# A change to a kernel

A Trainium2 kernel in raw Bass. Each change is traced through the code before it is run; then its result is given, and at the end why.

## The inputs

From the reference program:

~~~python
D_MODEL = 2048
BATCH = 1
SEQ = 256
DEPTH = 1
DN_HEADS = 16
DN_DK = 128
DN_DV = 128
DN_CONV = 4
DN_CHUNK = 64
DN_QK = DN_HEADS * DN_DK
DN_V = DN_HEADS * DN_DV
DA_HEADS = 16
DA_HEAD_DIM = 64
DA_V_DIM = 2 * DA_HEAD_DIM
DA_QK = DA_HEADS * 2 * DA_HEAD_DIM
DA_V = DA_HEADS * DA_V_DIM
Q_BLOCK = 128
D_FF = -(-8 * D_MODEL // (3 * 256)) * 256
DEEPNORM_ALPHA = (2 * DEPTH) ** 0.25
DEEPNORM_BETA = (8 * DEPTH) ** -0.25
LN_EPS = 1e-5
RMS_EPS = 1e-6
IN_SIZES = (DN_QK, DN_QK, DN_V, DN_V, DN_HEADS, DN_HEADS, DA_QK, DA_QK, DA_V, D_MODEL, D_MODEL)
D_IN = sum(IN_SIZES)
kernel_name = 'hybrid_gdn_diffattn_alibi_deepnorm'
_drawn_inputs = setup_inputs
def setup_inputs(seed: int = 0) -> dict:
    key = jax.random.key(seed)
    ks = jax.random.split(key, 16)
    f32 = jnp.float32
    bounds = _partition_bounds()
    def dense(k, shape, fan_in, gain=1.0):
        return jax.random.normal(k, shape, f32) * (gain * fan_in ** -0.5)
    col_scale = np.ones((D_IN,), np.float32)
    col_scale[bounds[2]:bounds[3]] = DEEPNORM_BETA
    col_scale[bounds[8]:bounds[9]] = DEEPNORM_BETA
    x = jax.random.normal(ks[0], (BATCH, SEQ, D_MODEL), f32)
    w_in = dense(ks[1], (DEPTH, D_MODEL, D_IN), D_MODEL) * jnp.asarray(col_scale)
    conv_w = dense(ks[2], (DEPTH, DN_CONV, 2 * DN_QK + DN_V), DN_CONV)
    a_log = jnp.log(jax.random.uniform(ks[3], (DEPTH, DN_HEADS), f32, 1.0, 16.0))
    dt = jnp.exp(jax.random.uniform(ks[4], (DEPTH, DN_HEADS), f32, math.log(1e-3), math.log(1e-1)))
    dt_bias = dt + jnp.log(-jnp.expm1(-dt))
    dn_norm_w = 1.0 + 0.02 * jax.random.normal(ks[5], (DEPTH, DN_DV), f32)
    da_lambda = 0.1 * jax.random.normal(ks[6], (DEPTH, 4, DA_HEAD_DIM), f32)
    da_norm_w = 1.0 + 0.02 * jax.random.normal(ks[7], (DEPTH, DA_V_DIM), f32)
    w_branch_a = dense(ks[8], (DEPTH, DN_V, D_MODEL), DN_V, DEEPNORM_BETA)
    w_branch_b = dense(ks[9], (DEPTH, DA_V, D_MODEL), DA_V, DEEPNORM_BETA)
    w_out = dense(ks[10], (DEPTH, D_MODEL, D_MODEL), D_MODEL, DEEPNORM_BETA)
    ln_g = 1.0 + 0.02 * jax.random.normal(ks[11], (DEPTH, 2, D_MODEL), f32)
    ln_b = 0.02 * jax.random.normal(ks[12], (DEPTH, 2, D_MODEL), f32)
    w_gate = dense(ks[13], (DEPTH, D_MODEL, D_FF), D_MODEL, DEEPNORM_BETA)
    w_up = dense(ks[14], (DEPTH, D_MODEL, D_FF), D_MODEL, DEEPNORM_BETA)
    w_down = dense(ks[15], (DEPTH, D_FF, D_MODEL), D_FF, DEEPNORM_BETA)
    return {'x': x, 'w_in': w_in, 'conv_w': conv_w, 'a_log': a_log, 'dt_bias': dt_bias,
            'dn_norm_w': dn_norm_w, 'da_lambda': da_lambda, 'da_norm_w': da_norm_w,
            'w_branch_a': w_branch_a, 'w_branch_b': w_branch_b, 'w_out': w_out,
            'ln_g': ln_g, 'ln_b': ln_b, 'w_gate': w_gate, 'w_up': w_up, 'w_down': w_down}
def setup_inputs(seed=0):
    import zlib
    import numpy as np
    out = dict(_drawn_inputs(seed))
    spreads = {}
    factors = {'a_log': 3.048, 'dn_norm_w': 8.0, 'da_lambda': 3.354, 'da_norm_w': 8.0}
    for name, (base, spread) in spreads.items():
        noise = np.random.default_rng([zlib.crc32(name.encode()), seed]).standard_normal(out[name].shape)
        drawn = base * np.exp(spread * noise) if base else spread * noise
        out[name] = __import__('jax').numpy.asarray(drawn.astype(out[name].dtype))
    for name, factor in factors.items():
        out[name] = (out[name] * factor).astype(out[name].dtype)
    return out
~~~

## The kernel

This version passes the check below. Parts that the changes do not touch are left out, as marked.

~~~python
import math
from contextlib import ExitStack
import numpy as np
import concourse.bass as bass
from concourse import mybir
F32 = mybir.dt.float32
I32 = mybir.dt.int32
F32R = mybir.dt.float32r
ALU = mybir.AluOpType
ACT = mybir.ActivationFunctionType
X = mybir.AxisListType.X
P = 128
D = 2048
SEQ = 256
TOK = SEQ // P
KC = D // P
HEADS = 16
HB = 4
NB = HEADS // HB
CH = 64
SB = 32
CONV = 4
D_FF = -(-8 * D // (3 * 256)) * 256
NG = 512
# ... lines 25 to 37 left out
MASK = (17, 18)
SCAN = 1
TURN = range(1, 7)
TURN_HI = 8
# ... lines 42 to 48 stand in the diff
GROWN = len(GROW)
OFF_P, OFF_T = 22, 23
TPG = KC // TK
RING = 4
# ... lines 53 to 80 left out
SC = {"beta": (0, 8), "eg": (8, 16), "tail": (16, 24), "gc": (24, 32)}
# ... lines 82 to 85 left out
def build(nc, xT, xrow, weights, w_ab, consts, early, params, lam_in, ln_in, out):
    ctx = ExitStack()
    def sb(name, shape, dt=F32):
        return ctx.enter_context(nc.sbuf_tensor(name, shape, dt))
    def sem(name):
        return ctx.enter_context(nc.semaphore(name))
    with ctx:
        act_x = sb("act_x", [P, 2, KC, SEQ], F32R)
        act_a = sb("act_a", [P, 2, KC, SEQ], F32R)
# ... lines 95 to 101 stand in the diff
        TTf = tmp("TTf", [P, 8, P])
        T = tmp("T", [P, 8, CH])
        Pm = tmp("Pm", [P, 8, CH])
        Tc = tmp("Tc", [P, 8, SB])
        Pc = tmp("Pc", [P, 8, SB])
        masks = tmp("masks", [P, 7, SB])
        vr = tmp("vr", [P, 2, HB, P])
# ... lines 109 to 115 stand in the diff
        dn.close()
        act_b = sb("act_b", [P, 2, KC, SEQ], F32R)
        gates = sb("gates", [P, 2, TOK, D])
        y = gates[:, 0]
# ... lines 120 to 148 left out
        turned = soft[:, 0:4 * SEQ].rearrange("p (c s) -> p c s", c=4)
# ... lines 150 to 154 left out
        B = [ctx.enter_context(nc.psum_tensor(f"B{i}", [P, NG], F32)) for i in range(4)]
        def c(name):
            a, b = CONST[name]
            return cst[:, a:b]
        def s_(name):
            a, b = SC[name]
            return cur[:, a:b]
# ... lines 162 to 167 stand in the diff
            if kind:
                return rawT[:, h, :]
            return B[h // 2][:, h % 2 * SEQ:(h % 2 + 1) * SEQ]
        def bc(ap, n):
            return ap.unsqueeze(2).broadcast_to([P, ap.shape[1], n])
# ... lines 173 to 176 left out
            return dsm[:, a:b]
        def by_body(ap):
            return ap.rearrange("p (j h) -> p j h", h=HB)
        def flat(ap):
# ... lines 181 to 187 stand in the diff
        warm = flat(TTf[:, :, :])
        centre, sums = (flat(QKT[:, :, :])[:, i * P:(i + 1) * P] for i in range(2))
        vtok = flat(kT[:, :, :]).rearrange("p (a q x) -> p a q x", a=4, x=SB)
        turn_v, turn_o, turn_c = (nc.dram_tensor(n, (4, SB, 4, 8 * SB), F32).ap() for n in ("turn_v", "turn_o", "turn_c"))
        moved = flat(qT[:, :, :]).rearrange("p (a q i) -> p a q i", a=4, i=SB)
        rawT = flat(vda[:, :, :]).rearrange("p (h s) -> p h s", h=HB)
        turn_q, turn_w = (nc.dram_tensor(n, (4, SB, 4, 8 * SB), F32).ap() for n in ("turn_q", "turn_w"))
        turn_p = nc.dram_tensor("turn_p", (4, SB, 4, 3 * SB), F32).ap()
        def landed(buf):
            return flat(buf[:, :, :]).rearrange("p (a q x) -> p a q x", a=4, x=SB)
        def last_four(jj):
            return isinstance(jj, int) and jj == NB - 1
# ... lines 200 to 244 left out
        q_kept, q_full, p_kept, p_full, w_kept, w_full = (sem(n) for n in "q_kept q_full p_kept p_full w_kept w_full".split())
        ln_full = sem("ln_full")
        lnT_full = sem("lnT_full")
        xres_full = [sem("xres_full0"), sem("xres_full1")]
        xres_used = sem("xres_used")
        out_full = sem("out_full")
# ... lines 251 to 261 stand in the diff
        N = {n: sem(n) for n in once + counted}
        class Chain:
            def __init__(self, eng, sm_, base=0):
                self.eng, self.sem, self.base, self.n = eng, sm_, base, 0
# ... lines 266 to 273 left out
        def by_block(dst):
# ... lines 275 to 305 left out
        def _(sp):
# ... lines 307 to 354 left out
            sp.wait_ge(N["dve_x1"], 8)
            sp.dma_start(lnp, ln_in[1]).then_inc(ln_full, 16)
            for i in range(8):
                t, cq = divmod(i, 4)
                sp.wait_ge(N["dve_x1"], 8 + i + 1)
# ... lines 360 to 363 left out
        def _(pe):
            def mm(o, l, r, start=True, stop=True):
                return nc.tensor.matmul(o, l, r, start=start, stop=stop)
# ... lines 367 to 407 left out
            def prologue(s):
# ... lines 409 to 428 left out
                if s == 8:
# ... lines 430 to 432 left out
                    mm(B[3][:, 64:96], centre, g_all[:, :]).then_inc(N["pe_sc0"], 1)
                if s == 9:
                    pe.wait_ge(N["act_gc"], 1)
                    nc.tensor.transpose(B[3][0:SB, P:2 * P], pz[:, 1, :], ident).then_inc(N["pe_gT"], 1)
# ... lines 437 to 443 left out
            def dn_conv(j, s):
# ... lines 445 to 448 left out
                if half == 0 and j:
                    pe.wait_ge(N["act_sqq"], 1 + j)
                for i in range(2):
                    for t in range(TOK):
                        h = 2 * half + i
                        last = nc.tensor.transpose(conv_in(0, h)[:, t * P:(t + 1) * P],
                                                   hraw[:, t, h * P:(h + 1) * P], ident)
# ... lines 456 to 459 left out
                return slice(q * SB, (q + 1) * SB)
            def dn_build(j, s):
                if s == 13:
# ... lines 463 to 480 stand in the diff
                    pe.wait_ge(N["dve_x"], 1 + GROWN * j + k + 1)
                    waits_end()
                    for i in range(8):
                        for q in range(4):
                            a = sub(q)
                            last = mm(B8[1][a, i, f0:f1], Pc[a, i, :], Pm[a, i, f0:f1])
                    last.then_inc(N["pe_x"], 1)
                if s == OFF_P:
                    pe.wait_ge(N["dve_t"], 1 + 2 * j + 1)
                    waits_end()
                    for i in range(8):
                        for q in (0, 2):
                            last = mm(C8[2][sub(q + 1), i, :], AT[sub(q), i, sub(q + 1)], Tc[sub(q), i, :])
                    last.then_inc(N["pe_p"], 1)
                if s == OFF_T:
                    pe.wait_ge(N["dve_p"], 1 + j + 1)
# ... lines 497 to 501 left out
                    last.then_inc(N["pe_t"], 1)
                if s == 25:
                    pe.wait_ge(N["dve_t"], 1 + 2 * (j + 1))
                    pe.wait_ge(N["act_tt"], 1 + j + 1)
                    waits_end()
                    for i in range(HB):
                        mm(B8[1][CH:P, i, :], AT[0:CH, i, CH:P], T[0:CH, i, :])
                        last = mm(B8[1][0:CH, HB + i, :], AT[0:CH, HB + i, CH:P], T[0:CH, HB + i, :])
                    last.then_inc(N["pe_p21"], 1)
                if s == 26:
                    pe.wait_ge(N["act_p21"], 1 + j + 1)
                    waits_end()
                    for i in range(HB):
                        mm(B8[2][0:CH, i, :], Pm[CH:P, i, :], TTf[CH:P, i, CH:P])
                        last = mm(B8[1][0:CH, i, :], Pm[0:CH, HB + i, :], Pm[0:CH, i, :])
                    last.then_inc(N["pe_x21"], 1)
# ... lines 518 to 527 stand in the diff
                    pe.wait_ge(N["dve_v"], 1 + 2 * j + 1)
                    for h in range(HB):
                        last = mm(B4[1][:, h, :], TTf[:, h, :], vr[:, 0, h, :])
# ... lines 531 to 537 stand in the diff
                    for h in range(HB):
                        last = mm(B4[3][:, h, :], QKT[:, h, :], vn[:, 0, h, :])
# ... lines 540 to 563 stand in the diff
                    pe.wait_ge(N["dve_oh"], 1 + 2 * j + t + 1)
                    for h in range(HB):
                        last = nc.tensor.transpose(B4[2 + t][:, h, :], od[:, t, h, :], ident)
                    last.then_inc(N["pe_oT"], 1)
            def da_mix(j, s):
                for h, s0 in enumerate(HEAD_SLOTS):
                    if s == PV_SLOTS[h]:
# ... lines 571 to 573 left out
                        o = B[3 if h % 2 == 0 else 0]
                        mm(o[:, 0:P], pT[:, 0:P], vda[:, 0, h * P:(h + 1) * P])
                        mm(o[:, P:2 * P], pT[:, P:2 * P], vda[:, 0, h * P:(h + 1) * P], True, False)
# ... lines 577 to 619 left out
            def first_up(n, g):
                pe.wait_ge(evac[0], g)
                for t in range(TOK):
                    for f in range(TPG):
                        if f % 2 == 0:
                            pe.wait_ge(N["dve_x1T"], 4 * t + f // 2 + 1)
# ... lines 626 to 648 left out
            def turn_x1(t, cq):
                i = 4 * t + cq
                pe.wait_ge(N["act_xn"], i + 1)
                if i >= 4:
                    pe.wait_ge(N["x1f"], i - 3)
# ... lines 654 to 656 left out
                last.then_inc(N["pe_x1T"], 1)
            for i in range(4):
# ... lines 659 to 666 left out
                else:
# ... lines 668 to 670 left out
                    end.then_inc(N["pe_y"], 1)
# ... lines 672 to 678 left out
            def down(piece, n, g, tiles, buf, cnt, place):
                pe.wait_ge(N["dve_mT"], 1 + cnt - 1)
                for i in range(4):
                    pe.wait_ge(evac[i % 2], g + i // 2)
                    if piece == 2 and i == 3:
                        for t in range(TOK):
                            for q in range(tiles):
# ... lines 686 to 689 left out
                                elif q == tiles - 1:
                                    end.then_inc(N["pe_y"], 1)
# ... lines 692 to 700 left out
        def _(act):
            def copy(o, i, scale=1.0):
                return nc.scalar.activation(o, i, ACT.Copy, scale=scale)
            def split(n, s):
                if isinstance(n, int) and n + s + AHEAD >= N_TILES:
                    return
                rounds, r = divmod(s + AHEAD, RING)
                act.wait_ge(raw_full[r], (16 // RING) * n + 16 * (rounds + 1))
                act.wait_ge(tile_used, n + s)
                copy(whi[:, r], raw[:, r]).then_inc(hi_done, 1)
# ... lines 711 to 731 left out
            def prologue(s):
# ... lines 733 to 736 left out
                if s == 5:
# ... lines 738 to 749 left out
                    last.then_inc(N["act_beta"], 1)
# ... lines 751 to 753 left out
                if s == 9:
# ... lines 755 to 767 left out
                    last.then_inc(N["act_gc"], 1)
                    act.wait_ge(N["pe_gT"], 1)
                    copy(sums[0:SB, :], B[3][0:SB, P:2 * P]).then_inc(N["act_gT"], 1)
                    act.wait_ge(N["act_gT"], 1)
# ... lines 772 to 775 left out
            def sums_in(j):
                act.wait_ge(N["dve_qk"], 1 + 2 * j)
# ... lines 778 to 783 left out
            def dn_evac(n, i, j):
# ... lines 785 to 789 left out
                elif i < 3:
# ... lines 791 to 801 left out
                    act.dma_start(turn_c.rearrange("a x b c -> (a x) (b c)"), flat(hraw[:, :, :])).then_inc(c_kept, 16)
                else:
                    act.wait_ge(N["dve_oh"], 1 + 2 * j)
                    rows_out(1, lambda t: zs[:, t, :], ACT.Silu)
            def dn_conv(j, s):
                for kind, slots in enumerate(CONV_SLOTS):
                    if s in slots:
                        half = slots.index(s)
                        if kind == 0:
                            act.wait_ge(N["pe_conv"], 1 + 2 * j + half + 1)
                        else:
                            act.wait_ge(N["dve_raw"], 1 + 2 * j + kind)
                        if half == 0:
                            act.wait_ge(N[("pe_ks", "dve_vS", "pe_qtok")[kind]], 1 + j)
# ... lines 816 to 829 stand in the diff
                    act.wait_ge(N["dve_g"], 1 + j + 1)
                for i in range(8 // parts * part, 8 // parts * (part + 1)):
                    last = nc.scalar.activation(decm[:, i, :], decm[:, i, :], ACT.Relu, bias=gcur[:, i:i + 1], scale=-1.0)
                if part == parts - 1:
                    last.then_inc(N["act_past"], 1)
            def decay(j):
# ... lines 836 to 842 stand in the diff
                    if s == DECAY[-1]:
                        decay(j)
                if s == 13 and isinstance(j, int):
                    past(j, 0, 1)
                if s == 13:
                    act.wait_ge(N["pe_ktok"], 1 + j + 1)
                    act.wait_ge(N["dve_oh"], 1 + 2 * j)
# ... lines 850 to 856 stand in the diff
                    decay(j)
                if s == 24:
                    act.wait_ge(N["dve_t"], 1 + 2 * j + 1)
# ... lines 860 to 865 left out
                    last.then_inc(N["act_tt"], 1)
                    silu(j, 1)
                if s == 25:
                    act.wait_ge(N["dve_t"], 1 + 2 * (j + 1))
                    act.wait_ge(N["act_tt"], 1 + j + 1)
# ... lines 871 to 885 left out
            def v_moves(j, s):
                if s == V_BLOCKS + 1:
                    act.wait_ge(N["dve_vS"], 1 + j + 1)
# ... lines 889 to 896 left out
            def dn_scan(j, s, alone=False):
# ... lines 898 to 901 left out
                if s == 1:
                    act.wait_ge(N["pe_so"], 1 + 2 * j + 1)
                    copy(S[:, :, :], B4[2]).then_inc(N["act_s"], 1)
# ... lines 905 to 917 stand in the diff
                    copy(hi(act_a, HB * j, HB, t * P, (t + 1) * P), B4[2 + t]).then_inc(N["act_oT"], 1)
            def body(n, evac_fn, mixes=()):
                for s in range(BODY):
                    split(n, s)
# ... lines 922 to 1034 left out
            def gates_late(s):
                if 24 <= s < 30:
# ... lines 1037 to 1041 left out
                    nc.scalar.activation(g, g, ACT.Sigmoid).then_inc(N["act_sig"], 1)
            body(N_GB, gb_evac, [lambda s: da_mix(NB - 1, s), lambda s: oa_moves(NB - 2, s), oa_last, gates_late])
            def turn_rows(n, place):
                buf, k = place
                act.wait_ge(N["pe_mT"], 1 + n + 1)
                for t in range(TOK):
                    copy(hi(buf, k, 4, t * P, (t + 1) * P), B4[t]).then_inc(N["act_mT"], 1)
# ... lines 1049 to 1063 left out
            def normalize(i, t, cq):
                act.wait_ge(N["act_var"], TOK * i + t + 1)
                yv = y[:, t, cq * NG:(cq + 1) * NG]
                nc.scalar.activation(yv, yv, ACT.Identity, bias=sm[:, 60 + t:61 + t], scale=sm[:, 58 + t:59 + t]
                                     ).then_inc(N["act_xn"], 1)
            def gain_x1(t, cq):
                i = 4 * t + cq
                act.wait_ge(N["pe_x1T"], i + 1)
                if i == 0:
                    act.wait_ge(N["dve_lnT"], 1)
                if i >= 4:
                    act.wait_ge(N["dve_x1T"], i - 3)
                    act.wait_ge(N["x1f"], i)
# ... lines 1077 to 1080 left out
                last.then_inc(N["x1f"], 1)
            def round_x1(t, cq):
                i = 4 * t + cq
                act.wait_ge(N["x1f"], i + 1)
                copy(act_a[:, 0, 4 * cq:4 * cq + 4, t * P:(t + 1) * P], xf[i % 4]).then_inc(N["act_x1T"], 1)
# ... lines 1086 to 1121 left out
            def up(n, g, cnt, place, cq=None):
                first = isinstance(n, int) and n == N_FFN
                for s in range(TPG - 1 if first else 0, 2 * TPG):
# ... lines 1125 to 1128 left out
                    if s == TPG - 1:
                        act.wait_ge(tile_used, n + TPG)
                        act.wait_ge(N["dve_m"], 1 + cnt)
                        if first:
                            act.wait_ge(N["dve_x1T"], 8)
# ... lines 1134 to 1149 left out
            for t in range(TOK):
                act.wait_ge(N["dve_var"], t + 1)
                nc.scalar.activation(sm[:, 58 + t:59 + t], sm[:, 56 + t:57 + t], ACT.Sqrt).then_inc(N["act_root"], 1)
        @block.gpsimd
        def _(pool):
# ... lines 1155 to 1157 left out
            ch = Chain(pool, N["pool_chain"], 1)
# ... lines 1159 to 1203 left out
        def _(dve):
            V = nc.vector
            def tt(o, a, b, op):
                return V.tensor_tensor(o, a, b, op)
# ... lines 1208 to 1215 left out
            def split(n, s):
                if isinstance(n, int) and n + s + AHEAD >= N_TILES:
                    return
                r = (s + AHEAD) % RING
                dve.wait_ge(hi_done, n + s + AHEAD + 1)
                dve.wait_ge(tile_used, n + s)
                tt(wlo[:, r], raw[:, r], whi[:, r], ALU.subtract).then_inc(lo_done, 1)
# ... lines 1223 to 1247 left out
            def prologue(s):
                if s == 0:
                    x_in(4)
                    dve.wait_ge(N["act_ab2"], 1)
                    tt(w_ab2[:, :, 2 * HEADS:4 * HEADS], w_first, w_ab2[:, :, 0:2 * HEADS], ALU.subtract
# ... lines 1253 to 1258 stand in the diff
                    m0, e0, i0 = (CONST[n][0] for n in ("pairs", "eye", "incl"))
                    levels = cst[:, m0:m0 + 6 * CH].rearrange("p (m c) -> p m c", c=CH)
                    for q in range(4):
                        a, f = slice(q * SB, (q + 1) * SB), q % 2 * SB
# ... lines 1263 to 1266 left out
                if s == 4:
                    a0 = CONST["negdist"][0]
                    pro(ts(c("same"), cst[:, a0:a0 + P], -1e9, ALU.is_ge))
                    pro(tt(c("after"), c("same"), ident, ALU.subtract))
# ... lines 1271 to 1299 left out
                if s == 6:
                    dve.wait_ge(N["act_beta"], 1)
# ... lines 1302 to 1304 left out
                if s == 10:
                    dve.wait_ge(N["act_gc"], 1)
# ... lines 1307 to 1309 left out
            def g_next(j):
                dve.wait_ge(N["act_decay"], 1 + j)
                V.tensor_copy(gcur[:, :].unsqueeze(1), scal[:, bass.ds(j, 1), NCUR:NCUR + 8]).then_inc(N["dve_g"], 1)
            def dn_conv(j, s):
# ... lines 1314 to 1324 left out
                for kind, slots in enumerate(CONV_SLOTS):
                    if s not in slots:
                        continue
                    half = slots.index(s)
                    link = Chain(dve, N["conv_chain"], 1 + CONV_LINKS * j + 2 * (2 * kind + half))
                    dve.wait_ge(N["act_tap"], 1 + 6 * j + 2 * kind + half + 1)
                    for back in range(1, CONV):
# ... lines 1332 to 1338 stand in the diff
                        else:
                            link(ins)
            def v_scaled(j, t):
                tt(vr[:, t].rearrange("p h (a x) -> p h a x", x=SB), by_source(vtok).rearrange("p (h t) a x -> p h t a x", t=TOK)[:, :, t],
                   d_("rinv")[:, HB * t:HB * (t + 1)].unsqueeze(2).unsqueeze(3).broadcast_to([P, HB, 4, SB]), ALU.mult
                   ).then_inc(N["dve_v"], 1)
            def dn_build(j, s, ch):
                if s == 12:
                    ch(V.tensor_copy(cur[:, :].unsqueeze(1), scal[:, bass.ds(j, 1), 0:NCUR]))
                if s == 1 and not isinstance(j, int):
# ... lines 1349 to 1355 stand in the diff
                    ch(tt(d_("e"), d_("e"), s_("beta"), ALU.mult))
                    seed(d_("rk"), d_("ss")).then_inc(N["dve_ss"], 1)
                if s == 14:
                    dve.wait_ge(N["act_decay"], 1 + j + 1)
# ... lines 1360 to 1368 stand in the diff
                        a = slice(q * SB, (q + 1) * SB)
                        last = tt(WT[a], AT[a, :, a], rep(masks[:, 1, :], 8)[a], ALU.mult)
                    ch(last)
                    ch(tt(Tc[:, :, :], WT, rep(masks[:, 0, :], 8), ALU.mult))
                    V.transpose(flat(Pc[:, :, :]), flat(Tc[:, :, :])).then_inc(N["dve_x"], 1)
                    ch(tt(TT, rep(masks[:, 6, :], 8), Tc[:, :, :], ALU.subtract))
                if s in GROW:
                    k = GROW[s]
                    dve.wait_ge(N["pe_x"], 1 + GROWN * j + k + 1)
                    if k == GROWN - 1:
                        ch(tt(TT, TT, B8[1][:, :, 0:SB], ALU.subtract))
                        V.transpose(Tc[:, :, :], TT).then_inc(N["dve_t"], 1)
                    else:
# ... lines 1382 to 1386 left out
                        tt(Pc[:, :, :], Tc[:, :, :], rep(masks[:, k + 2, :], 8), ALU.mult).then_inc(N["dve_x"], 1)
                if s in MASK:
                    i = MASK.index(s)
                    ch(tt(decm[:, 4 * i:4 * i + 4, :], decm[:, 4 * i:4 * i + 4, :], rep(c("same"), 4), ALU.mult))
                if s == OFF_P:
                    dve.wait_ge(N["pe_p"], 1 + j + 1)
                    V.tensor_copy(Pc[:, :, :], C8[2]).then_inc(N["dve_p"], 1)
                if s == OFF_T:
                    dve.wait_ge(N["pe_t"], 1 + j + 1)
# ... lines 1396 to 1398 left out
                    ch(ins)
                    V.transpose(T[SB:CH, :, 0:SB], TTf[0:SB, :, SB:CH]).then_inc(N["dve_t"], 1)
                if s == V_BLOCKS:
                    dve.wait_ge(N["act_silu"], 1 + 3 * j + 2)
# ... lines 1403 to 1409 stand in the diff
            def dn_scan(j, s, ch, alone=False):
                if s == 0:
                    dve.wait_ge(N["pool_rinv"], 1 + j + 1)
                    dve.wait_ge(v_full, 64 * (j + 1))
# ... lines 1414 to 1423 stand in the diff
                        tt(od[:, t], od[:, t], bc(d_("rs")[:, HB * t:HB * (t + 1)], P), ALU.mult
                           ).then_inc(N["dve_oh"], 1)
                if not alone and s == O_BLOCKS:
                    dve.wait_ge(N["dve_oh"], 1 + 2 * j + 2)
                    dve.wait_ge(v_kept, 16 * (j + 1))
                    for t in range(TOK):
                        last = V.transpose(stage[:, :, :, :].rearrange("p b (h t) x -> p h t b x", t=TOK)[:, :, t],
                                           od[:, t].rearrange("p h (b x) -> p h b x", x=SB))
# ... lines 1432 to 1438 left out
                if s in (0, 3):
                    t = s // 3
                    dve.wait_ge(N["pe_z"], 1 + 2 * j + t + 1)
# ... lines 1442 to 1452 stand in the diff
                if s == 4:
                    dve.wait_ge(N["pe_o1"], 1 + j + 1)
                    tt(od[:, 1], od[:, 1], B4[3], ALU.add).then_inc(N["dve_o1"], 1)
                if s == 6:
                    dve.wait_ge(N["act_osq"], 1 + j + 1)
                    ch(tt(od8, od8, zs8, ALU.mult))
                    ch(V.tensor_reduce(d_("os"), QKT[:, :, :], X, ALU.add))
                    dve.wait_ge(N["act_sqq"], 1 + j + 1)
                    ch(V.tensor_reduce(d_("qs"), AT[:, :, :], X, ALU.add))
                    ch(ts(d_("qs"), d_("qs"), P * RMS_EPS, ALU.mult, P * RMS_EPS ** 2, ALU.add))
                    ch(stt(d_("qs"), d_("os"), 1.0 / P, d_("qs"), ALU.mult, ALU.add))
# ... lines 1464 to 1474 left out
            def chained(name, base, fn, j, links, slots=BODY, **more):
                ch = Chain(dve, N[name], 1 + base)
# ... lines 1477 to 1625 left out
            dve.wait_ge(N["act_sig"], 6)
# ... lines 1627 to 1629 left out
            for g in range(3):
                for q in range(TPG):
# ... lines 1632 to 1638 left out
                    if s == 3:
# ... lines 1640 to 1642 left out
                        ins.then_inc(N["dve_lnT"], 1)
# ... lines 1644 to 1666 left out
            def shift(t):
                stt(sm[:, 60 + t:61 + t], lnmv[:, t, 0:1], -1.0, sm[:, 58 + t:59 + t], ALU.mult, ALU.mult
                    ).then_inc(N["act_var"], 1)
            def finish(t):
# ... lines 1671 to 1673 left out
                o, x, tmp = sm[:, 58 + t:59 + t], sm[:, 56 + t:57 + t], sm[:, 64:65]
                lnc(V.bn_aggr(lnmv[:, t, :], lnst[:, t, :, :].rearrange("p g s -> p (g s)")))
                ts(x, lnmv[:, t, 1:2], LN_EPS, ALU.add).then_inc(N["dve_var"], 1)
                centre(0)
                centre(1)
                dve.wait_ge(N["act_root"], t + 1)
                dve.wait_ge(N["dve_var"], t + 1)
# ... lines 1681 to 1689 left out
                for cq in range(4):
                    a = slice(cq * NG, (cq + 1) * NG)
                    stt(y[:, t, a], y[:, t, a], o, lnp[:, 1, a], ALU.mult, ALU.add).then_inc(N["dve_x1"], 1)
            def split_x1(t, cq):
                i = 4 * t + cq
                dve.wait_ge(N["act_x1T"], i + 1)
                tt(act_a[:, 1, 4 * cq:4 * cq + 4, t * P:(t + 1) * P], xf[i % 4],
                   act_a[:, 0, 4 * cq:4 * cq + 4, t * P:(t + 1) * P], ALU.subtract).then_inc(N["dve_x1T"], 1)
            def gain_x1(cq):
                i = 4 + cq
                dve.wait_ge(N["pe_x1T"], i + 1)
                dve.wait_ge(N["dve_x1T"], i - 3)
                dve.wait_ge(N["x1f"], i)
# ... lines 1703 to 1706 left out
                last.then_inc(N["x1f"], 1)
# ... lines 1708 to 1719 left out
            dve.wait_ge(N["pe_y"], 1)
# ... lines 1721 to 1752 left out
            def up(n, g, cnt, place, cq=None):
                first = isinstance(n, int) and n == N_FFN
                for s in range(TPG + 1 if first else 0, 2 * TPG):
# ... lines 1756 to 1758 left out
                    if cq is not None and s in GAIN:
                        t, a = GAIN.index(s), bass.ds(NG * cq, NG)
                        dve.wait_ge(ln_full, 64)
                        dve.wait_ge(N["pe_x1T"], 8)
                        tt(y[:, t, a], y[:, t, a], lnp[:, 0, a], ALU.mult).then_inc(N["gain_chain"], 1)
                        dve.wait_ge(N["gain_chain"], 1 + TOK * cq + t + 1)
                        tt(y[:, t, a], y[:, t, a], lnp[:, 1, a], ALU.add).then_inc(N["dve_x1"], 1)
# ... lines 1766 to 1774 left out
            def down_half(piece, n, g, i, tiles, cnt, place):
                for e in range(2):
# ... lines 1777 to 1781 left out
                    if piece == i == e == 0:
                        dve.wait_ge(N["dve_x1"], 8)
# ... lines 1784 to 1787 left out
            def down_last(n, g, tiles, cnt, place):
                for i in range(4):
# ... lines 1790 to 1800 left out
                    for t in range(TOK):
                        if i == 3 and t == 0:
                            dve.wait_ge(N["pe_y"], 2)
# ... lines 1804 to 1917 left out
~~~

## The check

Each version is built for the chip and then run in the instruction-level simulator with its race detector on. The run must end, and the outputs must be finite and agree with the reference within bounds. A version can fail by a data race, a semaphore race, a deadlock, NaN or inf, wrong values, a read of memory that it has not written, or a refusal by the build. The simulator fills memory that was never written with NaN and refuses most reads of bytes that still belong to an earlier tile.

## Change 1, to the kernel above

~~~diff
--- before.py
+++ after.py
@@ -42,7 +42,7 @@
 GAIN = (11, 13)
 XP = [(0, 2), (2, 4), (4, 8), (8, 12), (12, 16)]
 HALVED = 2
-DECAY = range(5, 9)
+SUMS, DECAY = 4, range(6, 10)
 WARM = 2
 LATE_LO = 4
 GROW = {17: 0, 18: 1, 19: 2, 20: 3, 21: 4}
@@ -95,7 +95,13 @@
         dn = ExitStack()
         def tmp(name, shape):
             return dn.enter_context(nc.sbuf_tensor(name, shape, F32))
-        cT = tmp("cT", [P, 3, HB, SEQ])
+        K0, I0, S0, Q0, V0 = 0, HB * SEQ, HB * SEQ + P, HB * (SEQ + P) + P, HB * (2 * SEQ + P) + P
+        cS = tmp("cS", [P, V0 + HB * SEQ])
+        cT = [cS[:, a:a + HB * SEQ].rearrange("p (h s) -> p h s", h=HB) for a in (K0, V0, Q0)]
+        eye = cS[:, I0:I0 + P]
+        S = cS[:, S0:S0 + HB * P].rearrange("p (h d) -> p h d", h=HB)
+        def beside(a, b):
+            return cS[:, a:a + 2 * (b - a)].rearrange("p (w r) -> p w r", w=2)[:, :, 0:P]
         decm = tmp("decm", [P, 8, P])
         AT = tmp("AT", [P, 8, P])
         QKT = tmp("QKT", [P, 8, P])
@@ -109,7 +115,6 @@
         ktail = tmp("ktail", [P, HB, P])
         vn = tmp("vn", [P, 2, HB, P])
         od = tmp("od", [P, 2, HB, P])
-        S = tmp("S", [P, HB, P])
         zs = tmp("zs", [P, 2, NG])
         stage = tmp("stage", [P, 4, 8, SB])
         oT = tmp("oT", [P, 4, 8, SB])
@@ -162,6 +167,7 @@
         ident = c("ident")
         B4 = [b[:, :].rearrange("p (h d) -> p h d", h=HB) for b in B]
         B8 = [b[:, :].rearrange("p (h d) -> p h d", h=8) for b in B]
+        W4 = [b[:, :].rearrange("p (u w d) -> p u w d", u=2, w=2) for b in B]
         C8 = [b[:, 0:8 * SB].rearrange("p (h d) -> p h d", h=8) for b in B]
         TT, WT = Pm[:, :, 0:SB], Pm[:, :, SB:CH]
         def conv_in(kind, h):
@@ -181,7 +187,7 @@
             return ap.rearrange("p a b -> p (a b)")
         def units(buf):
             return buf[:, :, :, :].rearrange("p t h d -> p (t h) d")
-        xt4 = [cT[:, 0], cT[:, 1], cT[:, 2], flat(units(vn)).rearrange("p (h s) -> p h s", h=HB)]
+        xt4 = [cT[0], cT[1], cT[2], flat(units(vn)).rearrange("p (h s) -> p h s", h=HB)]
         xres = [b[:, :, :].rearrange("p h s -> p (h s)").rearrange("p (t n) -> p t n", t=TOK) for b in (qT, kT)]
         w_first = flat(AT[:, :, :])[:, 0:NG].rearrange("p (k c) -> p k c", c=2 * HEADS)
         w_ab2 = act_a[:, 0, 0:4, :].rearrange("p a b -> p (a b)").rearrange("p (k c) -> p k c", c=4 * HEADS)
@@ -251,11 +257,11 @@
         x_hi = sem("x_hi")
         x_lo = sem("x_lo")
         once = """pe_passed pe_ab pe_abT act_ab2 dve_ab2 act_abT dve_two pe_sc0 act_pro dve_pro dve_sc0 act_tot dve_lam act_lam
-            dve_lnT dve_x1 pe_x1T x1f act_x1T dve_x1T pe_y act_beta act_gc pe_gT act_gT act_var dve_var act_root act_sig act_xn pro_chain ln_chain""".split()
+            dve_lnT dve_eye dve_x1 pe_x1T x1f act_x1T dve_x1T pe_y act_beta act_gc pe_gT act_gT act_var dve_var act_root act_sig act_xn pro_chain ln_chain""".split()
         counted = """pe_conv dve_raw dve_conv act_silu dve_cw act_tap
-            dve_g act_past act_decay pe_ktok act_sqk dve_ktail pe_kk dve_at dve_t act_tt dve_x pe_x pe_p dve_p pe_t
+            dve_g act_past act_decay pe_ktok act_sqk dve_ktail dve_at dve_t act_tt dve_x pe_x pe_p dve_p pe_t
             pe_p21 act_p21 pe_x21 act_x21 dve_vS dve_v pe_kq dve_qk
-            pe_z dve_vn pe_so act_s act_o0 pe_ks dve_r pe_o1 dve_o1 pe_qtok act_osq act_sqq
+            pe_z dve_vn pe_so act_s act_o0 pe_ks dve_r pe_o1 dve_o1 act_sq1 pe_qtok act_osq act_sqq
             dve_oh dve_oS pe_oT act_oT dve_oT
             dve_qkT pe_s dve_s1 dve_mx act_exp dve_pd dve_pT pe_pv act_oss dve_oh2 dve_qkS dve_wS
             act_oT2 dve_oT2 dve_m pe_mT dve_turn act_mT dve_mT dve_qs pool_rs dve_ss pool_rinv dve_os pool_os pool_chain conv_chain build_chain scan_chain da_chain gain_chain""".split()
@@ -463,18 +469,12 @@
                     pe.wait_ge(N["act_silu"], 1 + 3 * j + 1)
                     pe.wait_ge(N["dve_conv"], 1 + 6 * j + 2)
                     pe.wait_ge(N["act_sqq"], 1 + j)
+                    pe.wait_ge(N["dve_eye"], 1)
                     for t in range(TOK):
                         for h in range(HB):
-                            last = nc.tensor.transpose(B4[3 - 2 * t][:, h, :], cT[:, 0, h, t * P:(t + 1) * P], ident)
+                            a = K0 + h * SEQ + t * P
+                            last = mm(W4[2 * t + h // 2][:, h % 2], cS[:, a:a + P], beside(a, I0))
                     last.then_inc(N["pe_ktok"], 1)
-                if s == 14:
-                    pe.wait_ge(N["act_sqk"], 1 + 2 * j + 2)
-                    pe.wait_ge(N["dve_ktail"], 1 + j + 1)
-                    for t in range(TOK):
-                        for h in range(HB):
-                            kc = cT[:, 0, h, t * P:(t + 1) * P]
-                            last = mm(B4[2 + t][:, h, :], kc, kc)
-                    last.then_inc(N["pe_kk"], 1)
                 if s in GROW:
                     k = GROW[s]
                     f0, f1 = SB if k == 0 else 0, SB if k == GROWN - 1 else CH
@@ -518,10 +518,9 @@
             def dn_scan(j, s, alone=False):
                 if s == 0:
                     pe.wait_ge(N["act_silu"], 1 + 3 * j + 3)
-                    for t in range(TOK):
-                        for h in range(HB):
-                            last = mm(B4[3 * t][:, h, :], cT[:, 0, h, t * P:(t + 1) * P], cT[:, 2, h, t * P:(t + 1) * P])
-                        last.then_inc(N["pe_kq"], 1)
+                    for h in range(HB):
+                        last = mm(B4[0][:, h, :], cT[0][:, h, 0:P], cT[2][:, h, 0:P])
+                    last.then_inc(N["pe_kq"], 1)
                 s -= SCAN
                 if s == 0:
                     pe.wait_ge(N["act_x21"], 1 + j + 1)
@@ -531,7 +530,7 @@
                     last.then_inc(N["pe_z"], 1)
                 if s == 1:
                     pe.wait_ge(N["dve_vn"], 1 + 2 * j + 1)
-                    pe.wait_ge(N["dve_qk"], 1 + 2 * j + 2)
+                    pe.wait_ge(N["dve_qk"], 1 + 2 * j + 1)
                     for h in range(HB):
                         last = mm(B4[2][:, h, :], ktail[:, h, :], vn[:, 0, h, :])
                     last.then_inc(N["pe_so"], 1)
@@ -540,24 +539,26 @@
                     last.then_inc(N["pe_so"], 1)
                 if s == 2:
                     pe.wait_ge(N["act_s"], 1 + j + 1)
+                    pe.wait_ge(N["act_o0"], 1 + j + 1)
                     for h in range(HB):
-                        mm(B4[1][:, h, :], cT[:, 0, h, P:SEQ], S[:, h, :])
-                        last = mm(B4[0][:, h, :], cT[:, 2, h, P:SEQ], S[:, h, :])
+                        a = S0 + h * P
+                        mm(W4[h // 2][:, h % 2], cT[0][:, h, P:SEQ], beside(a, Q0 + h * SEQ + P))
+                        last = mm(W4[2 + h // 2][:, h % 2], cT[2][:, h, P:SEQ], beside(I0, a))
                     last.then_inc(N["pe_ks"], 1)
                 if s == 3:
                     pe.wait_ge(N["dve_r"], 1 + j + 1)
+                    pe.wait_ge(N["act_sq1"], 1 + j + 1)
                     for h in range(HB):
                         last = mm(B4[2][:, h, :], TTf[:, HB + h, :], vr[:, 1, h, :])
                     last.then_inc(N["pe_z"], 1)
                 if s == 4:
                     pe.wait_ge(N["dve_vn"], 1 + 2 * j + 2)
-                    pe.wait_ge(N["act_o0"], 1 + j + 1)
+                    pe.wait_ge(N["dve_qk"], 1 + 2 * j + 2)
                     for h in range(HB):
                         last = mm(B4[3][:, h, :], QKT[:, HB + h, :], vn[:, 1, h, :])
                     last.then_inc(N["pe_o1"], 1)
-                    for t in range(TOK):
-                        for h in range(HB):
-                            last = nc.tensor.transpose(B4[t][:, h, :], cT[:, 2, h, t * P:(t + 1) * P], ident)
+                    for h in range(HB):
+                        last = nc.tensor.transpose(B4[0][:, h, :], cT[2][:, h, 0:P], ident)
                     last.then_inc(N["pe_qtok"], 1)
                 if alone and s in OT_SLOTS:
                     t = OT_SLOTS.index(s)
@@ -816,14 +817,14 @@
                             act.wait_ge(N["dve_cw"], 1 + j + 1)
                         for i in range(2):
                             h = 2 * half + i
-                            last = nc.scalar.activation(cT[:, kind, h, :], conv_in(kind, h), ACT.Copy,
+                            last = nc.scalar.activation(cT[kind][:, h, :], conv_in(kind, h), ACT.Copy,
                                                         scale=cw[:, kind, h, CONV - 1:CONV])
                         last.then_inc(N["act_tap"], 1)
                     if s == slots[1] + 1 and kind != 1:
                         silu(j, kind)
             def silu(j, kind):
                 act.wait_ge(N["dve_conv"], 1 + 6 * j + 2 * kind + 2)
-                nc.scalar.activation(cT[:, kind], cT[:, kind], ACT.Silu).then_inc(N["act_silu"], 1)
+                nc.scalar.activation(cT[kind], cT[kind], ACT.Silu).then_inc(N["act_silu"], 1)
             def past(j, part, parts):
                 if part == 0:
                     act.wait_ge(sums_full, 16 * (j + 1))
@@ -836,7 +837,7 @@
                 act.wait_ge(N["act_past"], 1 + j + 1)
                 nc.scalar.activation(decm[:, :, :], decm[:, :, :], ACT.Exp, scale=-1.0).then_inc(N["act_decay"], 1)
             def dn_build(j, s):
-                if s == 2 and not isinstance(j, int):
+                if s == SUMS and not isinstance(j, int):
                     sums_in(j)
                 if s in DECAY and not isinstance(j, int):
                     past(j, s - DECAY[0], len(DECAY))
@@ -850,7 +851,7 @@
                     for t in range(TOK):
                         for h in range(HB):
                             i = HB * t + h
-                            last = nc.scalar.activation(QKT[:, i, :], B4[3 - 2 * t][:, h, :], ACT.Square,
+                            last = nc.scalar.activation(QKT[:, i, :], W4[2 * t + h // 2][:, h % 2, 1], ACT.Square,
                                                         accum_out=d_("ss")[:, i:i + 1])
                         last.then_inc(N["act_sqk"], 1)
                 if s == 14 and isinstance(j, int):
@@ -905,13 +906,16 @@
                     act.wait_ge(N["pe_so"], 1 + 2 * j + 2)
                     act.wait_ge(N["dve_oS"], 1 + j)
                     copy(od[:, 0], B4[3]).then_inc(N["act_o0"], 1)
+                if s == 2:
+                    act.wait_ge(N["pe_ks"], 1 + j + 1)
+                    for b in range(2):
+                        last = nc.scalar.activation(AT[:, 4 + 2 * b:6 + 2 * b, :], W4[2 + b][:, :, 0], ACT.Square)
+                    last.then_inc(N["act_sq1"], 1)
                 if s == 5:
                     act.wait_ge(N["dve_o1"], 1 + j + 1)
                     nc.scalar.activation(QKT[:, :, :], od8, ACT.Square).then_inc(N["act_osq"], 1)
                     act.wait_ge(N["pe_qtok"], 1 + j + 1)
-                    for t in range(TOK):
-                        last = nc.scalar.activation(AT[:, 4 * t:4 * t + 4, :], B4[t], ACT.Square)
-                    last.then_inc(N["act_sqq"], 1)
+                    nc.scalar.activation(AT[:, 0:4, :], B4[0], ACT.Square).then_inc(N["act_sqq"], 1)
                 if alone and s - 1 in OT_SLOTS:
                     t = OT_SLOTS.index(s - 1)
                     act.wait_ge(N["pe_oT"], 1 + t + 1)
@@ -1253,6 +1257,7 @@
                        ).then_inc(N["dve_ab2"], 1)
                 if s == 4:
                     dve.wait_ge(const_full, 48)
+                    V.tensor_copy(eye, ident).then_inc(N["dve_eye"], 1)
                     tt(pz[0:4 * HEADS, 3, :], ident[0:4 * HEADS, 0:2 * HEADS], ident[0:4 * HEADS, 2 * HEADS:4 * HEADS],
                        ALU.add).then_inc(N["dve_two"], 1)
                 if s == 11:
@@ -1332,7 +1337,7 @@
                         for i in range(2):
                             h = 2 * half + i
                             w = cw[:, kind, h, CONV - 1 - back:CONV - back]
-                            dst = cT[:, kind, h, back:SEQ]
+                            dst = cT[kind][:, h, back:SEQ]
                             ins = stt(dst, conv_in(kind, h)[:, 0:SEQ - back], w, dst, ALU.mult, ALU.add)
                         if back == CONV - 1:
                             ins.then_inc(N["dve_conv"], 1)
@@ -1349,7 +1354,9 @@
                     g_next(j)
                 if s == 13:
                     dve.wait_ge(N["act_sqk"], 1 + 2 * j + 1)
-                    tt(ktail[:, :, :], B4[3], bc(s_("tail")[:, 0:HB], P), ALU.mult).then_inc(N["dve_ktail"], 1)
+                    for b in range(2):
+                        last = tt(ktail[:, 2 * b:2 * b + 2, :], W4[b][:, :, 1], bc(s_("tail")[:, 2 * b:2 * b + 2], P), ALU.mult)
+                    last.then_inc(N["dve_ktail"], 1)
                     dve.wait_ge(N["act_sqk"], 1 + 2 * j + 2)
                     ch(ts(d_("ss"), d_("ss"), RMS_EPS, ALU.add))
                     ch(V.reciprocal(d_("e"), d_("ss")))
@@ -1360,9 +1367,9 @@
                     dve.wait_ge(N["pe_x21"], 1 + j)
                     ch(tt(AT[:, :, :], decm[:, :, :], bc(d_("e"), P), ALU.mult))
                 if s == 15:
-                    dve.wait_ge(N["pe_kk"], 1 + j + 1)
-                    for t in range(TOK):
-                        last = tt(AT[:, 4 * t:4 * t + 4, :], B4[2 + t], AT[:, 4 * t:4 * t + 4, :], ALU.mult)
+                    dve.wait_ge(N["pe_ktok"], 1 + j + 1)
+                    for b in range(4):
+                        last = tt(AT[:, 2 * b:2 * b + 2, :], W4[b][:, :, 0], AT[:, 2 * b:2 * b + 2, :], ALU.mult)
                     last.then_inc(N["dve_at"], 1)
                     dve.wait_ge(N["dve_at"], 1 + j + 1)
                     for q in range(4):
@@ -1403,7 +1410,7 @@
                     if not isinstance(j, int):
                         dve.wait_ge(o_kept, 16 * j)
                     V.transpose(stage[:, :, :, :].rearrange("p b q x -> p q b x"),
-                                cT[:, 1].rearrange("p h (q b x) -> p (h q) b x", q=TOK, x=SB)).then_inc(N["dve_vS"], 1)
+                                cT[1].rearrange("p h (q b x) -> p (h q) b x", q=TOK, x=SB)).then_inc(N["dve_vS"], 1)
             blocks_in = hraw[:, :, :].rearrange("p t (c b x) -> p t c b x", c=4, x=SB)
             def blocks_out(dst):
                 return dst.rearrange("p c (t a x) -> p t c a x", t=TOK, x=SB)
@@ -1414,10 +1421,8 @@
                     for t in range(TOK):
                         v_scaled(j, t)
                 if s == 1:
-                    for t in range(TOK):
-                        dve.wait_ge(N["pe_kq"], 1 + 2 * j + t + 1)
-                        tt(QKT[:, 4 * t:4 * t + 4, :], B4[3 * t], decm[:, 4 * t:4 * t + 4, :], ALU.mult
-                           ).then_inc(N["dve_qk"], 1)
+                    dve.wait_ge(N["pe_kq"], 1 + j + 1)
+                    tt(QKT[:, 0:4, :], B4[0], decm[:, 0:4, :], ALU.mult).then_inc(N["dve_qk"], 1)
                 if s == O_SCALED:
                     dve.wait_ge(N["pool_rs"], 1 + j + 1)
                     for t in range(TOK):
@@ -1442,11 +1447,20 @@
                     tt(vn[:, t], B4[1 + t], bc(d_("e")[:, HB * t:HB * (t + 1)], P), ALU.mult).then_inc(N["dve_vn"], 1)
                 if s == 2:
                     dve.wait_ge(N["pe_ks"], 1 + j + 1)
-                    eg = bc(s_("eg")[:, HB:2 * HB], P)
-                    ch(tt(vn[:, 1], B4[1], eg, ALU.mult))
+                    eg = [bc(s_("eg")[:, HB + 2 * b:HB + 2 * b + 2], P) for b in range(2)]
+                    for b in range(2):
+                        last = tt(vn[:, 1, 2 * b:2 * b + 2], W4[b][:, :, 0], eg[b], ALU.mult)
+                    ch(last)
                     tt(vr[:, 1], vr[:, 1], vn[:, 1], ALU.subtract)
-                    tt(od[:, 1], B4[0], eg, ALU.mult).then_inc(N["dve_r"], 1)
+                    dve.wait_ge(N["act_sq1"], 1 + j + 1)
+                    for b in range(2):
+                        last = tt(od[:, 1, 2 * b:2 * b + 2], W4[2 + b][:, :, 1], eg[b], ALU.mult)
+                    last.then_inc(N["dve_r"], 1)
                     dve.wait_ge(N["dve_r"], 1 + j + 1)
+                    for b in range(2):
+                        i = 4 + 2 * b
+                        last = tt(QKT[:, i:i + 2, :], W4[b][:, :, 1], decm[:, i:i + 2, :], ALU.mult)
+                    last.then_inc(N["dve_qk"], 1)
                 if s == 3:
                     dve.wait_ge(evac[1], 2 * j + 2)
                     ch(tt(zs8, zs8, rep(par[:, slice(*PARAM["dnw"])], 8), ALU.mult))
~~~

### Trace

1. The diff, hunk by hunk.
 - `SUMS, DECAY = 4, range(6, 10)`: sums load moves from slot 2 to 4, decay from 5..8 to 6..9.
 - `cS` replaces `cT` and `S`; adds `eye` and `beside`; V now lies last.
 - `W4` views each bank as [P, 2, 2, 128]; `xt4` uses list indices.
 - Semaphores: `dve_eye` and `act_sq1` added, `pe_kk` removed.
 - PE slot 13: one product per (t, h) into banks 0..3; slot 14 block removed.
 - PE scan: kq only for t=0; ks in four banks; new waits; qtok only for t=0.
 - ACT: `sqk` reads W4; new `sq1`; `sqq` reads B0 only.
 - DVE: `eye` copy, W4 readers in slots 13 and 15, second `dve_qk` in scan slot 2.

2. Offsets. K0=0, I0=1024, S0=1152, Q0=1664, V0=2688, width 3712 floats. `beside(a, b)` slices up to 2b-a, and its second window begins at b.
 - Ktok, a=0: r=1024, end 2048. Middle (h=1, t=1), a=384: r=640, end 1664. Last, a=896: r=128, end 1152.
 - `beside(S0+h*P, Q0+h*SEQ+P)`: h=0 gives 1152/1792, end 2432; h=3 gives 1536/2560, end 3584.
 - `beside(I0, a)`: ends 1280 to 2048.
 All stay below 3712. Every r is at least 128, so `0:P` is full.

3. Space. The old dn group sums to 3072+1024*3+1024+512+512+256+256+224+1024+512+1024+1024+512+1024*3 = 16096 floats; the new one to 16224. `act_b` plus `gates`, allocated after `dn.close()`, take 16384, so the peak does not rise. The buffers after `cS` shift by at most 640 floats. `act_b` now ends inside T instead of after Pm. T and Pm are last read by PE at slots 25 and 26, before the scan. Which lines first write `act_b` and `gates` is left out; buffers now under a different half remain scan-era or older, so no printed line shows an exposure.

4. Are the products the right ones? Slot 13: lhsT is K chunk [dk, tok], rhs is [K chunk | eye], out [P, 2, 128] in bank 2t+h//2. w=0 is K^T K, w=1 is K^T, 256 columns inside one 2 KiB bank. The readers agree: `sqk` takes `[:, h % 2, 1]`, ktail takes W4[0], W4[1] w=1 (t=0, heads 2b, 2b+1), and AT takes w=0 for i=2b..2b+1, which is 4t+h for b=2t+h//2. Every matmul has start=True and none accumulates, so cleared written-bits do no harm.

5. Scan ks: K1 against [S | Q1] gives K1S in w=0 and the t=1 kq in w=1, banks h//2. Q1 against [eye | S] gives Q^T in w=0 and Q1S in w=1, banks 2+h//2. DVE reads vn from w=0 of b, od from w=1 of 2+b, QKT 4+2b from w=1 of b with `decm` of the same index; ACT squares w=0 into AT 4+2b. Values and operand order match the removed products.

6. Who writes `eye` before PE reads it? `V.tensor_copy(eye, ident).then_inc(N["dve_eye"], 1)` follows `const_full`, and PE waits `N["dve_eye"], 1`. The `xt4` views cover K, V, Q and vn, never 1024..1152. S is written by `copy(S[:, :, :], B4[2])` and PE waits `act_s`. Closed.

7. Slot 13 now takes B0 and B2 as well. Are they free? For group j, `act_sqq >= 1+j` covers B0's reader and, through ACT's wait on `dve_o1`, B3's. B1 was last read by the second qk and B2 by the second vn; PE waited for both (`dve_qk` 2, `dve_vn` 2) at scan slot 4. The K convolution used B0 and B1; `act_silu` and `dve_conv` close its readers. Prologue bank users are partly left out.

8. Bank conflicts among readers at slots 13..15. DVE waits the first `act_sqk` and then reads B0 and B1 while ACT reads B2 and B3. It waits the second before proceeding, so slot 15 reads four banks with ACT finished. The Trainium skill counts even two simultaneous readers on one bank and quadrant as a collision; here they never share a bank.

9. The removed slot 14 also dropped PE waits on `act_sqk` and `dve_ktail`. The next PE write of these banks, GROW k=0 into B1, waits `dve_x`, which DVE raises after ktail, after both `act_sqk` waits and after `dve_at`. The ktail read in scan slot 1 waits `dve_vn`, later on DVE than the ktail write. Both remain ordered.

10. Scan ks overwrites four banks. B0: qk read, PE waits `1 + 2 * j + 1`. B1: vn, `dve_vn`. B2: `act_s`. B3: the new `act_o0` wait. Afterwards DVE reads B0 and B1 while ACT reads B2 and B3; DVE waits `act_sq1` before touching B2 and B3. PE's z into B2 waits `dve_r` and `act_sq1` while DVE reads only B0 and B1. o1 into B3 and qtok into B0 wait the second `dve_qk`. Clean.

11. Is AT free for `sq1` at scan slot 2? Its last PE reads (p21) precede ks in program order, and the Trainium skill states that matmuls complete in program order; `act.wait_ge(N["pe_ks"])` covers them. DVE's reads in slot 15 precede those. The next AT write is DVE slot 14, after the reduce that waits `act_sqq`. QKT[4:8]: ACT's `sqk` writes were awaited by DVE, and PE reads it after `dve_qk` 2. No race.

12. Counters. `dve_qk` remains two per group (1+2j+1, 1+2j+2). `pe_kq` becomes one, and the DVE wait becomes `1 + j + 1`. `act_sqq` and `act_sq1` are one each. For j=0, 1, 3 the act_sq1 targets are 2, 3, 5. The chain links per slot are unchanged: one `ch(last)` for one former `ch`, with DVE FIFO covering the earlier half. Net semaphores: plus one.

13. Deadlock? `sums_in` at ACT slot 4 waits for qk of the previous scan, whose second half is in scan slot 2, slot 3 after SCAN. Its chain is ACT slot 2 (`act_s`, `act_o0`), PE ks, ACT `sq1`, DVE qk: all before ACT slot 4. `act_o0` depends on `dve_oS` of the earlier group. Decay ends at slot 9, and DVE first needs it at slot 14. DVE's waits in scan slot 2 need only earlier or parallel work. No cycle; `decm` is not reloaded before its second half is read.

14. Overwriting K waits `pe_ks`, its last reader; overwriting Q waits `pe_qtok`, issued after ks. V is one run read by DVE's transpose, guarded by `dve_vS`. GpSimd touches no new operand, and each new DVE op has one PSUM input. The two-run moving operand is a dim-0 partition pattern with 2x128 free elements.

15. Weighing: no fault follows from the printed lines. The riskiest access is the second qk reading `decm[4:8]` and W4[0..1] late, while sums are to be reloaded; `SUMS = 4` with `act.wait_ge(N["dve_qk"], 1 + 2 * j)` closes the memory side, and PE's `dve_qk` 2 wait closes the banks. The remaining doubt is left-out bank users and the overlay shift. The forecast is a pass.

Verdict before the run: it passes the check (chance of passing: 85 in 100).

### Result

The version passed the check.

## Why change 1 passed

A near version failed with a data race:

~~~text
PsumBankConflict: PSUM bank conflict (core 0): DVE READ(B2) and the earlier Activation READ(B2) both use PSUM bank 6, partitions 0-31, and nothing orders them: the earlier instruction is Activation instruction #121 and engine DVE is only synchronized with Activation instructions through #120.
Prior Instruction I-9418 : ACT Activation wait:S[pe_ks]>=R[Activation_tmp_9415] out=[dt.float32@AT_set+512:[[1024, 128], [1, 256]]] in=[dt.float32@B2_set:[[512, 128], [256, 2], [1, 128]], 0, 1, 0] func=ActivationFunctionType.Square 
[cut]
~~~

From that version to this one:

~~~diff
--- before.py
+++ after.py
@@ -1453,4 +1453,5 @@
                     ch(last)
                     tt(vr[:, 1], vr[:, 1], vn[:, 1], ALU.subtract)
+                    dve.wait_ge(N["act_sq1"], 1 + j + 1)
                     for b in range(2):
                         last = tt(od[:, 1, 2 * b:2 * b + 2], W4[2 + b][:, :, 1], eg[b], ALU.mult)
~~~

The tightest place is scan slot 2. One `pe_ks` increment releases two engines onto the same banks. ACT squares `W4[2 + b][:, :, 0]` and DVE multiplies `W4[2 + b][:, :, 1]`, so B2 and B3 are each read by both. The columns are disjoint, but a bank is shared. The rule comes from the Trainium skill's PSUM page: two engines on one bank and quadrant collide, reads against reads included. The message applies the same rule.

`dve.wait_ge(N["act_sq1"], 1 + j + 1)` keeps it right: the increment sits on the second `Square`, and ACT's queue is FIFO. Of PSUM, DVE's earlier work in that slot reads only `W4[0]` and `W4[1]`.

The near version lacks only that wait. Its prior access, I-9418, is the `Square` of B2 into `AT_set+512`, which is b=0 (4 times 128 floats), waiting only on `pe_ks`. DVE is "only synchronized with Activation instructions through #120", and this is #121. The DVE instruction is cut; likely it is the `od` product at b=0. PE's own wait on `act_sq1` in slot 3 cannot help, since it comes after the `od` product.

The other reads also close: `act_sqk` separates ACT from DVE at slot 13, and `dve_qk` and `act_o0` free B0 and B3 before PE rewrites them. A chip run is not run.

The trace in hindsight. The forecast was right. Step 10 decided it: it states that "DVE waits `act_sq1` before touching B2 and B3", the exact wait whose absence failed the near version. Step 15 ranked another access as the riskiest, the late second qk; the run pair points to the `od` product instead.

Step 14 is false in "each new DVE op has one PSUM input": `V.tensor_copy(eye, ident)` has none, its source being in SBUF. Step 11 is loose in "The next AT write is DVE slot 14": ACT's `act_sqq` Square writes `AT[:, 0:4, :]` before that, though it does not touch the half that `sq1` wrote, so the conclusion stands.

The offsets in step 2, the totals 16096, 16224 and 16384 in step 3 and the targets 2, 3, 5 in step 12 recount correctly. Steps 3 and 7 rested partly on left-out lines, as did step 13 for the ACT and DVE slot offset in the scan. The simulator pass settles the overlay and deadlock doubts for that run only.

To carry over. When a change packs two results into one PSUM bank for two different engines to read after one matmul increment, check that one reader waits for the other, even for disjoint columns.
